# Start of the projection phase: batched loads of the first weight group, a new order of the opening DMAs, and a tighter Scalar and Vector schedule for the input norm and transposes

A Trainium2 kernel in raw Bass, reviewed for correctness before it was run.

## The reference

~~~python
import jax, jax.numpy as jnp
from jax import lax
import numpy as np
D_MODEL = 1024
BATCH = 1
SEQ = 1024
DEPTH = 1
D_MIX = D_MODEL
RET_HEADS = 8
RET_HEAD_DIM = 64
RET_WIDTH = RET_HEADS * RET_HEAD_DIM
RET_CHUNK = 128
ROPE_BASE = 10000.0
DSA_HEADS = 8
DSA_HEAD_DIM = 64
DSA_WIDTH = DSA_HEADS * DSA_HEAD_DIM
DSA_LATENT = 128
IDX_HEADS = 8
IDX_DIM = 64
IDX_TOPK_MAX = 256
Q_BLOCK = 128
PLE_DIM = 256
D_FF = -(-8 * D_MODEL // (3 * 256)) * 256
EPS = 1e-6
IN_COLS = 4 * RET_WIDTH + DSA_WIDTH + DSA_LATENT + IDX_HEADS * IDX_DIM + IDX_DIM + IDX_HEADS
kernel_name = "hymba_style_retention_dsa_hybrid"
def rms_norm(x, g):
    xf = x.astype(jnp.float32)
    y = xf * lax.rsqrt(jnp.mean(xf * xf, axis=-1, keepdims=True) + EPS)
    return (y * g.astype(jnp.float32)).astype(x.dtype)
def layer_norm(x, g, b):
    xf = x.astype(jnp.float32)
    mu = jnp.mean(xf, axis=-1, keepdims=True)
    var = jnp.mean(jnp.square(xf - mu), axis=-1, keepdims=True)
    y = (xf - mu) * lax.rsqrt(var + EPS)
    return (y * g.astype(jnp.float32) + b.astype(jnp.float32)).astype(x.dtype)
def rotate(x, positions):
    d = x.shape[-1]
    inv_freq = 1.0 / (ROPE_BASE ** (jnp.arange(0, d, 2, dtype=jnp.float32) / d))
    ang = positions.astype(jnp.float32)[:, :, None] * inv_freq
    cos = jnp.cos(ang)[:, :, None, :]
    sin = jnp.sin(ang)[:, :, None, :]
    xf = x.astype(jnp.float32)
    x1, x2 = xf[..., : d // 2], xf[..., d // 2:]
    return jnp.concatenate([x1 * cos - x2 * sin, x1 * sin + x2 * cos], axis=-1)
def retention_chunkwise(q, k, v):
    B, S, H, d = q.shape
    C = RET_CHUNK
    N = S // C
    log_g = jnp.log1p(-jnp.power(2.0, -5.0 - jnp.arange(H, dtype=jnp.float32)))
    q = q.astype(jnp.float32).reshape(B, N, C, H, d)
    k = (k.astype(jnp.float32) * (d ** -0.5)).reshape(B, N, C, H, d)
    v = v.astype(jnp.float32).reshape(B, N, C, H, d)
    i = jnp.arange(C, dtype=jnp.float32)
    diff = i[:, None] - i[None, :]
    decay = jnp.where(diff >= 0, jnp.exp(log_g[:, None, None] * jnp.maximum(diff, 0.0)), 0.0)
    scores = jnp.einsum('bnihd,bnjhd->bnhij', q, k) * decay
    intra = jnp.einsum('bnhij,bnjhe->bnihe', scores, v)
    zeta = jnp.exp(log_g[None, :] * (C - 1 - i)[:, None])
    kv = jnp.einsum('bnjhd,bnjhe->bnhde', k * zeta[None, None, :, :, None], v)
    chunk_decay = jnp.exp(log_g * C)[None, :, None, None]
    def step(R, kv_n):
        return chunk_decay * R + kv_n, R
    _, R_prev = lax.scan(step, jnp.zeros((B, H, d, d), jnp.float32), jnp.moveaxis(kv, 1, 0))
    R_prev = jnp.moveaxis(R_prev, 0, 1)
    xi = jnp.exp(log_g[None, :] * (i + 1.0)[:, None])
    cross = jnp.einsum('bnihd,bnhde->bnihe', q * xi[None, None, :, :, None], R_prev)
    return (intra + cross).reshape(B, S, H, d)
def dsa_sparse_attention(q_lat, c_kv, qi, ki, wi):
    B, S, H, C = q_lat.shape
    NB = S // Q_BLOCK
    topk = min(IDX_TOPK_MAX, S // 4)
    s_idx = jnp.arange(S)
    b_idx = jnp.arange(B)[:, None, None]
    def to_blocks(a):
        return jnp.moveaxis(a.reshape((B, NB, Q_BLOCK) + a.shape[2:]), 1, 0)
    def block(args):
        ql_b, qi_b, wi_b, start = args
        t = start + jnp.arange(Q_BLOCK)
        rel = jax.nn.relu(jnp.einsum('bthd,bsd->bths', qi_b, ki).astype(jnp.float32))
        iscore = jnp.einsum('bths,bth->bts', rel, wi_b.astype(jnp.float32))
        causal = s_idx[None, :] <= t[:, None]
        iscore = jnp.where(causal[None], iscore, -jnp.inf)
        _, sel = lax.top_k(iscore, topk)
        valid = sel <= t[None, :, None]
        kv_sel = c_kv[b_idx, sel]
        logits = jnp.einsum('bthc,btkc->bthk', ql_b, kv_sel).astype(jnp.float32)
        logits = jnp.where(valid[:, :, None, :], logits, -jnp.inf)
        probs = jax.nn.softmax(logits, axis=-1).astype(kv_sel.dtype)
        return jnp.einsum('bthk,btkc->bthc', probs, kv_sel)
    starts = jnp.arange(NB, dtype=jnp.int32) * Q_BLOCK
    o = lax.map(block, (to_blocks(q_lat), to_blocks(qi), to_blocks(wi), starts))
    return jnp.moveaxis(o, 0, 1).reshape(B, S, H, C)
def split_cols(proj):
    sizes = (RET_WIDTH,) * 4 + (DSA_WIDTH, DSA_LATENT, IDX_HEADS * IDX_DIM, IDX_DIM, IDX_HEADS)
    out, o = [], 0
    for sz in sizes:
        out.append(proj[..., o:o + sz])
        o += sz
    return out
def setup_inputs(seed: int = 0) -> dict:
    key = jax.random.key(seed)
    ks = jax.random.split(key, 24)
    f32 = jnp.float32
    def nrm(k, shape, fan_in):
        return jax.random.normal(k, shape, f32) * (fan_in ** -0.5)
    def gain(k, shape):
        return 1.0 + 0.02 * jax.random.normal(k, shape, f32)
    def bias(k, shape):
        return 0.02 * jax.random.normal(k, shape, f32)
    L = DEPTH
    x = jax.random.normal(ks[0], (BATCH, SEQ, D_MODEL), f32)
    p = jax.random.normal(ks[1], (DEPTH, BATCH, SEQ, PLE_DIM), f32)
    offsets = jax.random.randint(ks[2], (BATCH, 1), 0, 1024, dtype=jnp.int32)
    positions = offsets + jnp.arange(SEQ, dtype=jnp.int32)[None, :]
    return {
        "x": x,
        "p": p,
        "positions": positions,
        "pre_mix_g": gain(ks[3], (L, D_MODEL)),
        "w_in": nrm(ks[4], (L, D_MODEL, IN_COLS), D_MODEL),
        "ret_norm_g": gain(ks[5], (L, RET_HEADS, RET_HEAD_DIM)),
        "ret_norm_b": bias(ks[6], (L, RET_HEADS, RET_HEAD_DIM)),
        "kv_norm_g": gain(ks[7], (L, DSA_LATENT)),
        "idx_k_norm_g": gain(ks[8], (L, IDX_DIM)),
        "idx_k_norm_b": bias(ks[9], (L, IDX_DIM)),
        "w_uk": nrm(ks[10], (L, DSA_HEADS, DSA_HEAD_DIM, DSA_LATENT), DSA_HEAD_DIM),
        "w_uv": nrm(ks[11], (L, DSA_HEADS, DSA_LATENT, DSA_HEAD_DIM), DSA_LATENT),
        "w_out": nrm(ks[12], (L, D_MIX, D_MODEL), D_MIX),
        "post_mix_g": gain(ks[13], (L, D_MODEL)),
        "pre_ffn_g": gain(ks[14], (L, D_MODEL)),
        "w_ffn_gate": nrm(ks[15], (L, D_MODEL, D_FF), D_MODEL),
        "w_ffn_up": nrm(ks[16], (L, D_MODEL, D_FF), D_MODEL),
        "w_ffn_down": nrm(ks[17], (L, D_FF, D_MODEL), D_FF),
        "post_ffn_g": gain(ks[18], (L, D_MODEL)),
        "w_ple_up": nrm(ks[19], (L, PLE_DIM, D_MODEL), PLE_DIM),
        "w_ple_gate": nrm(ks[20], (L, D_MODEL, D_MODEL), D_MODEL),
        "ple_norm_g": gain(ks[21], (L, D_MODEL)),
    }
def reference(x, p, positions, pre_mix_g, w_in, ret_norm_g, ret_norm_b, kv_norm_g,
              idx_k_norm_g, idx_k_norm_b, w_uk, w_uv, w_out, post_mix_g, pre_ffn_g,
              w_ffn_gate, w_ffn_up, w_ffn_down, post_ffn_g, w_ple_up, w_ple_gate, ple_norm_g):
    B, S, _ = x.shape
    for i in range(DEPTH):
        h = rms_norm(x, pre_mix_g[i])
        proj = h @ w_in[i]
        r_q, r_k, r_v, r_g, a_q, a_c, i_q, i_k, i_w = split_cols(proj)
        rq = rotate(r_q.reshape(B, S, RET_HEADS, RET_HEAD_DIM), positions)
        rk = rotate(r_k.reshape(B, S, RET_HEADS, RET_HEAD_DIM), positions)
        rv = r_v.reshape(B, S, RET_HEADS, RET_HEAD_DIM)
        ry = retention_chunkwise(rq, rk, rv).astype(x.dtype)
        ry = layer_norm(ry, ret_norm_g[i], ret_norm_b[i]).reshape(B, S, RET_WIDTH)
        y_ret = jax.nn.silu(r_g) * ry
        aq = a_q.reshape(B, S, DSA_HEADS, DSA_HEAD_DIM)
        c_kv = rms_norm(a_c, kv_norm_g[i])
        q_lat = jnp.einsum('bshd,hdc->bshc', aq, w_uk[i]) * (DSA_HEAD_DIM ** -0.5)
        qi = i_q.reshape(B, S, IDX_HEADS, IDX_DIM)
        ki = layer_norm(i_k, idx_k_norm_g[i], idx_k_norm_b[i])
        wi = i_w * ((IDX_HEADS ** -0.5) * (IDX_DIM ** -0.5))
        o_lat = dsa_sparse_attention(q_lat, c_kv, qi, ki, wi)
        y_dsa = jnp.einsum('bshc,hcd->bshd', o_lat, w_uv[i]).reshape(B, S, DSA_WIDTH)
        mix = jnp.concatenate([y_ret, y_dsa], axis=-1) @ w_out[i]
        x = x + rms_norm(mix, post_mix_g[i])
        f = rms_norm(x, pre_ffn_g[i])
        f = (jax.nn.silu(f @ w_ffn_gate[i]) * (f @ w_ffn_up[i])) @ w_ffn_down[i]
        x = x + rms_norm(f, post_ffn_g[i])
        e = p[i] @ w_ple_up[i]
        gate = jax.nn.sigmoid(x @ w_ple_gate[i])
        x = x + rms_norm(gate * e, ple_norm_g[i])
    return x
_drawn_inputs = setup_inputs
def setup_inputs(seed=0):
    import zlib
    import numpy as np
    out = dict(_drawn_inputs(seed))
    spreads = {}
    factors = {'ret_norm_g': 20.082,
     'ret_norm_b': 19.814,
     'kv_norm_g': 5.943,
     'idx_k_norm_g': 3.347,
     'idx_k_norm_b': 3.91,
     'post_mix_g': 3.679,
     'pre_ffn_g': 3.819,
     'post_ffn_g': 19.524,
     'ple_norm_g': 23.85}
    for name, (base, spread) in spreads.items():
        noise = np.random.default_rng([zlib.crc32(name.encode()), seed]).standard_normal(out[name].shape)
        drawn = base * np.exp(spread * noise) if base else spread * noise
        out[name] = __import__('jax').numpy.asarray(drawn.astype(out[name].dtype))
    for name, factor in factors.items():
        out[name] = (out[name] * factor).astype(out[name].dtype)
    return out
~~~

## The kernel before

This version passed the check below.

Parts that the change does not touch are left out, as marked.

~~~python
from contextlib import ExitStack
import numpy as np
import concourse.bass as bass
from concourse import mybir
F32 = mybir.dt.float32
F32R = mybir.dt.float32r
I32 = mybir.dt.int32
ALU = mybir.AluOpType
ACT = mybir.ActivationFunctionType
AX = mybir.AxisListType
P = 128
S = 1024
D = 1024
RT = S // P
KT = D // P
H = 8
HD = 64
NP = H // 2
FF = 2816
FT = FF // P
PLE = 256
TOPK = 256
B0 = TOPK // P
C_RET, C_AQ, C_AC, C_IQ, C_IK, C_IW = 0, 2048, 2560, 2688, 3200, 3264
SMALL = P + HD + H
RW = 640
RV, RG_ = 2 * P, 4 * P
EPS = 1e-6
NONCAUSAL = -3.0e38
PICKED = -3.4e38
MASKED = -1.0e30
ROUNDS = TOPK // 8
UNROLL = 8
TWO_PI = 2.0 * np.pi
MAGIC = 12582912.0
PI_CAP = 3.1415925
def shape_tables():
# ... lines 38 to 41 left out
    return np.tile(inv_freq, (P, 1)), np.eye(P, dtype=np.float32), scales
# ... lines 43 to 47 left out
def build(nc, x, p, positions, pre_mix_g, w_in, ret_norm_g, ret_norm_b, kv_norm_g, idx_k_norm_g,
# ... lines 49 to 53 left out
    kb = 1024
    def sb(name, shape, at, dt=F32):
        return nc.alloc_sbuf_tensor_at(name, shape, dt, offset=base + int(at * kb))
    def sem(name):
        return nc.alloc_semaphore(name)
    TAB = sb("tab", [P, P], 0)
    ID = TAB[:, :]
    SML = sb("sml", [P, 256], 0.75)
    KVG = sb("kvg", [P, P], 1.75)
    IKG = sb("ikg", [P, HD], 2.25)
    IKB = sb("ikb", [P, HD], 2.5)
    INV = sb("inv", [P, 32], 2.75)
    COS = sb("cos", [P, RT, 32], 3)
    SIN = sb("sin", [P, RT, 32], 4)
    RT2 = sb("rt2", [P, 256], 5)
    TRI = sb("tri", [P, 2 * P], 6)
    WI = sb("wi", [P, RT, H], 7)
    M8 = sb("m8", [P, 8], 7.25)
    SCL = sb("scl", [P, RT, 2 * H], 7.5)
    POSI = sb("posi", [P, RT], 7.3125, I32)
    cols = {}
    at = 0
    for name, n in (("ss0", 8), ("v0", 8), ("rs0", 8), ("half", 16), ("ssn", 16), ("vn", 16), ("rsn", 16),
                    ("mu", 8), ("pos", 8), ("sum", 16), ("rsum", 16), ("nmax", 4), ("ssm", 8), ("vm", 8),
                    ("rsm", 8), ("ssf", 8), ("vf", 8), ("rsf", 8)):
        cols[name] = SML[:, at:at + n]
        at += n
    assert at <= 256
    XTH = sb("xth", [P, KT, S], 12, F32R)
    XTL = sb("xtl", [P, KT, S], 44, F32R)
    WBH = [sb(f"wbh{i}", [P, KT, 512], 76 + 32 * i, F32R) for i in range(2)]
    WBL = [sb(f"wbl{i}", [P, KT, 512], 92 + 32 * i, F32R) for i in range(2)]
    XN = [sb(f"xn{r}", [P, D], 148 + 4 * r if r < RT - 1 else 8) for r in range(RT)]
    RAW = [sb(f"raw{i}", [P, 512], 140 + 2 * i if i < 4 else 184.5 + 2 * i) for i in range(8)]
    QW = S - B0 * P
    QS = sb("qs", [P, H, QW], 148, F32R)
    AQ = sb("aq", [P, NP, S], 148)
    CKVT = sb("ckvt", [P, S], 164)
    CKV = sb("ckv", [P, RT, P], 8)
    sc_off = [sum(range(B0 + 1, b + 1)) * P for b in range(B0, RT)]
    SC = [sb(f"sc{b}", [P, (b + 1) * P], 176 + sc_off[b - B0] * 4 / kb) for b in range(B0, RT)]
    GIN = sb("gin", [P, D], 176)
    ANG = sb("ang", [P, RT, 32], 180)
    ANK = sb("ank", [P, RT, 32], 181)
    ANR = sb("anr", [P, RT, 32], 182)
    NTMP = sb("ntmp", [P, RT, P], 176)
    NXM = sb("nxm", [P, RT, HD], 184)
    KN = sb("kn", [P, RT, P], 186)
    KH = sb("kh", [P, S], 192.5, F32R)
    KL = sb("kl", [P, S], 196.5, F32R)
    AC = sb("ac", [P, RT, SMALL], 200.5)
    STG = [sb(f"stg{i}", [P, RW], 200.5 + 2.5 * i) for i in range(2)]
    RT1 = sb("rt1", [P, 256], 205.5)
    RP = [sb(f"rp{i}", [P, RT, RW], 108 + 20 * i) for i in range(2)]
    QKT = [sb("qkt0", [P, RT, 256], 60), sb("qkt1", [P, RT, 256], 24)]
    ST = [sb(f"st{i}", [P, 256], 36 + i) for i in range(3)]
    RST = [sb("rst0", [P, RT, P], 72), sb("rst1", [P, RT, P], 54)]
    O = [sb(f"o{i}", [P, RT, P], 42 + 4 * i) for i in range(2)]
    SGR = [sb("sgr0", [P, RT, P], 50), sb("sgr1", [P, RT, P], 172)]
    PT1 = sb("pt1", [P, RT, P], 20)
    Y = sb("y", [P, RT, P], 12)
    RG = sb("rg", [P, 512], 16)
    RB = sb("rb", [P, 512], 18)
    YRT = [sb(f"yrt{i}", [P, S], a) for i, a in enumerate((168, 192.5, 196.5, 200.5))]
    WO = sb("wo", [P, KT, D], 76)
    WUK = sb("wuk", [P, H, P], 64)
    WUV = sb("wuv", [P, H, P], 68)
    FTR = sb("ftr", [P, KT, S], 12)
    XR = [sb(f"xr{i}", [P, D], 44 + 4 * i) for i in range(2)]
    GPO = sb("gpo", [P, D], 52)
    GPF = sb("gpf", [P, D], 56)
    QL = [sb("ql0", [P, H, P], 108), sb("ql1", [P, H, P], 60)]
    LM = [sb(f"lm{i}", [P, S], 112 + 4 * i) for i in range(2)]
    PT = [sb(f"pt{i}", [P, S], 120 + 4 * i) for i in range(2)]
    OTS = [sb(f"ots{i}", [P, 512], 128 + 2 * i) for i in range(2)]
    YD = sb("yd", [P, 512], 132)
    YDT = sb("ydt", [P, NP, P], 134)
    MXS = sb("mxs", [P, D], 136)
    FN = sb("fn", [P, D], 140)
    JK = sb("jk", [P, D], 144)
    FTH = [sb(f"fth{i}", [P, KT, 512], a, F32R) for i, a in enumerate((148, 44))]
    FTL = sb("ftl", [P, KT, S], 12, F32R)
    WR0 = [sb(f"wrf{j}", [P, KT, P], a) for j, a in enumerate((72, 108))]
    RAWS = [sb(f"raws{i}", [P, 2, KT, P], a) for i, a in enumerate((60, 164))]
    WH = [sb(f"wh{i}", [P, 2, KT, P], 172 + 16 * i, F32R) for i in range(2)]
    WL = [sb(f"wl{i}", [P, 2, KT, P], 180 + 16 * i, F32R) for i in range(2)]
    SG = [sb("sg0", [P, 512], 204), sb("sg1", [P, 512], 10)]
    GH = [sb(f"gh{i}", [P, KT, P], a, F32R) for i, a in enumerate((68, 108))]
    GL = [sb(f"gl{i}", [P, KT, P], a, F32R) for i, a in enumerate((60, 164))]
    UH = [sb(f"uh{i}", [P, 4, P], a, F32R) for i, a in enumerate((72, 136))]
    UL = [sb(f"ul{i}", [P, 4, P], a, F32R) for i, a in enumerate((66, 170))]
    SS = [sb(f"ss{i}", [P, 4, 4, P], a) for i, a in enumerate((2, 188))]
    SSL = [sb(f"ssl{i}", [P, 4, 4, P], a, F32R) for i, a in enumerate((2, 188))]
    SSH = [sb(f"ssh{i}", [P, 4, 4, P], a, F32R) for i, a in enumerate((172, 196))]
    T_AT = {1: (76, 100), 2: (92, 120), 3: (84, 112), 4: (128, 140)}
    TS = {i: sb(f"ts{i}", [P, 4, 512], a[0]) for i, a in T_AT.items()}
    TL = {i: sb(f"tl{i}", [P, 4, 512], a[0], F32R) for i, a in T_AT.items()}
    TH = {i: sb(f"th{i}", [P, 4, 512], a[1], F32R) for i, a in T_AT.items()}
# ... lines 152 to 154 left out
    HBP = [sb(f"hbp{i}", [P, 2, 512], a) for i, a in enumerate((136, 108))]
    HBX = sb("hbx", [P, 4, S], 12)
    HB = [[HBX[:, 2 * j:2 * j + 2, 512:S] for j in range(2)],
          [sb(f"hb{j}", [P, 2, 512], 180 + 4 * j)[:, :, :] for j in range(2)]]
    WT = {b: sb(f"wt{b}", [P, 512], a) for b, a in ((11, 10), (12, 46), (21, 50), (22, 74))}
    RING = ((60, 62, 64, 66), (172, 174, 176, 178), (2, 4, 6, 8), (68, 70, 72, 168), (188, 190, 192, 194),
            (196, 198, 200, 202))
    RWA = [sb(f"ra{i}", [P, 512], a[0]) for i, a in enumerate(RING)]
    RWB = [sb(f"rb{i}", [P, 512], a[1]) for i, a in enumerate(RING)]
    AL = [sb(f"al{i}", [P, 512], a[0], F32R) for i, a in enumerate(RING)]
    BL = [sb(f"bl{i}", [P, 512], a[1], F32R) for i, a in enumerate(RING)]
    AH = [sb(f"ah{i}", [P, 512], a[2], F32R) for i, a in enumerate(RING)]
    BH = [sb(f"bh{i}", [P, 512], a[3], F32R) for i, a in enumerate(RING)]
    FO = sb("fo", [P, 2, RT, 512], 12)
    FO0 = sb("fo0", [P, RT, 512], 28)
    FO1 = sb("fo1", [P, RT, 512], 12)
    WG = sb("wg", [P, KT, 2, D], 76, F32R)
    WGR = sb("wgr", [P, KT, 2, D], 76)
    WUR = sb("wur", [P, 2, D], 156)
    WUH = sb("wuh", [P, 2, D], 148, F32R)
    WUL = sb("wul", [P, 2, D], 156, F32R)
    PTR = sb("ptr", [P, 2, S], 180)
    PTH = sb("pth", [P, 2, S], 44, F32R)
    PTL = sb("ptl", [P, 2, S], 52, F32R)
    XS = [[sb(f"xs{i}{j}", [P, 512], a) for j, a in enumerate(b)] for i, b in enumerate(((164, 166), (10, 74)))]
    X2H = [sb(f"x2h{i}", [P, KT, P], a, F32R) for i, a in enumerate((180, 196))]
    X2L = [sb(f"x2l{i}", [P, KT, P], a, F32R) for i, a in enumerate((184, 200))]
    GPF2 = sb("gpf2", [P, D], 140)
    GPL = sb("gpl", [P, D], 144)
    UU = [sb("uu0", [P, D], 172), sb("uu1", [P, D], 176)]
    SGG = sb("sgg", [P, D], 2)
    JK2 = sb("jk2", [P, 512], 204)
    JF = sb("jf", [P, D], 6)
    SMF = sb("smf", [P, 64], 206.25)
    PS = ctx.enter_context(nc.psum_tensor("ps", [P, 8 * 512], F32))
    def bank(i, n=512):
        return PS[:, 512 * i:512 * i + n]
    names = """a_sq v_var p_rs v_xn t_xt a_xh v_xl v_ang a_trig a_whi v_qlo a_kh v_kl p_wlo t_unit a_ev
        v_link p_link v_nrm p_nrs v_kn v_ac t_nt a_nt t_ix a_rl v_acc p_caus v_mask p_tri p_rot
        t_rb a_rb t_sc a_st p_st t_ro a_o a_silu p_zero v_lnv p_lnr v_y t_yr a_yrt
        t_lg v_lm a_ex t_tp a_tp t_pv a_ots t_ms a_ms v_ms a_mss v_mv p_mr v_x1 a_fss v_fv p_fr v_fn
        a_fth v_ftl v_ts v_tl v_ws v_hs v_wt move_wt a_gh v_gl t_gu a_sg v_ht a_dhh v_dhl t_dn a_fo v_fo
        a_wgh v_wgl a_pth v_ptl a_sqs v_wv p_wr v_x2 t_x2 a_x2h v_x2l t_gt t_em a_sig v_u v_uv p_ur
        v_out load_cd load_tab load_pos load_const load_gin load_gain load_wuk load_wo
        load_retg load_pn st_x1""".split()
    s = {n: sem(n) for n in names}
    load_x = [sem(f"load_x{i}") for i in range(RT)]
    load_raw = [sem(f"load_raw{i}") for i in range(8)]
    st_ret = [sem(f"st_ret{i}") for i in range(2)]
    st_out = [sem(f"st_out{i}") for i in range(2)]
    load_rp = [[sem(f"load_rp{i}{h}") for h in "ab"] for i in range(2)]
    load_xr = [sem(f"load_xr{i}") for i in range(2)]
    load_wr = [sem(f"load_wr{i}") for i in range(2)]
    load_dr = [sem(f"load_dr{i}") for i in range(6)]
    st_h = [sem(f"st_h{i}") for i in range(2)]
    load_wg = [sem(f"load_wg{i}") for i in range(2)]
    load_xs = [sem(f"load_xs{i}") for i in range(2)]
    NCH = 7
    block = ctx.enter_context(nc.Block())
    def pair(j, n=1024):
        return PS[:, 1024 * j:1024 * j + n]
    def raw_slot(n):
        return n if n < KT else n % 4
    def raw_count(n):
        return 32 + (16 * ((n - KT) // 4 + 1) if n >= KT else 0)
    def width(c):
        return SMALL if c == 0 else 512
    def unit_width(g):
        return 512 - B0 * P if KT <= g < KT + 4 else width(g // KT)
    IX0, ITEMS, PER = 2 * KT, (RT - B0) * H, 3
    def items(g):
        return range(max(0, (g - IX0) * PER), min(ITEMS, (g - IX0 + 1) * PER)) if g >= IX0 else range(0)
    EARLY, BETWEEN = 22, 2
    BESIDE = {0: 0, 1: 8, 2: 10, 3: 12, 4: 13, 5: 13, 6: 14}
    ROUND_HEADS = (3, 4, 3, 4, 3, 4, 4, 3, 0, 5, 7, 2, 1, 5)
    beside = [(RT - 3, n) for n in range(EARLY + 2 * BETWEEN, ROUNDS)]
    beside += [(b, n) for b in (RT - 2, RT - 1) for n in range(ROUNDS)]
    assert sum(BESIDE.values()) == len(beside)
    assert all(sum(BESIDE[i] for i in range(b)) >= sum(c[0] <= b for c in beside) for b in range(RT - 3, RT))
    def rounds_beside(t):
        b, h = divmod(t, H)
        return ROUND_HEADS[:BESIDE.get(b, 0)].count(h)
    HALF = (slice(0, HD), slice(HD, P))
    def query_cols(g):
        return slice(0, 512 - B0 * P) if g < KT + 4 else slice(512 - B0 * P, S - B0 * P)
    KEYS_AT = KT + 5
    LAST = NCH * KT
    YR_LAG = 3
    RAHEAD = 3
    RO_LAG = 2
    STEPS = RT * H
    ADD_LAG, SQ_LAG, FV_LAG, FN_LAG, FT_LAG = 7, 8, 9, 10, 11
    TAIL = FT_LAG + 1
    YR_STEP = {1: NP - 2, 9: NP - 1}
    def at_block(t, lag):
        b, h = divmod(t - lag, H)
        return b if h == H - 1 and 0 <= b < RT else None
    def ret_pair_due(n):
        hp, r = divmod(n - YR_LAG, RT)
# ... lines 254 to 281 left out
    ROWS_IN_TURN = (4, 5, 6, 7, 0, 1, 2, 3)
# ... lines 283 to 285 left out
    PROLOGUE = ((0, 0), (1, 0), (0, 1), (1, 1))
    G0 = 2
    PRODUCTS = (1, 6, 5, 7, 2, 4, 3)
# ... lines 289 to 305 left out
    GU_ALL = gu_at(FT - 1, 3)
    FH = FT // 2
# ... lines 308 to 314 left out
        return 64 * (phi // 2) + 64
    ROW_SUMS_AT = {2 * phi + 2: phi for phi in range(1, FH - 1)}
    WT_ORDER = tuple(range(FH - 2)) + (FH - 1, FH - 2)
    WT_AT = dict(zip(list(range(3, 2 * FH - 2, 2)) + [2 * FH - 2, 2 * FH - 1], WT_ORDER))
    def wt_landed(phi):
        return 128 * WT_ORDER.index(phi) + 64
    def wt_stored(phi):
        return 128 * WT_ORDER.index(phi) + 128
    DOWN = (1, 6, 2, 7, 5, 4, 3)
    DSTEPS = len(DOWN) * FH
    DRING = 6
    DOWN_ROWS = {1: ("h", 0, 0), 6: ("sum", 0, 0), 2: ("h", FH, 0), 7: ("sum", 0, 1), 5: ("sum", 1, 1),
                 4: ("h", FH, 1), 3: ("sum", 1, 0)}
    DOWN_COLS = {1: ("w", 0, 0), 6: ("sum", 2, 0), 2: ("w", FH, 0), 7: ("sum", 1, 0), 5: ("sum", 0, 0),
                 4: ("sum", 3, 0), 3: ("w", FH, 1)}
    DOWN_BANK = {1: 0, 2: 0, 5: 0, 3: 0, 6: 4, 7: 4, 4: 4}
    def last_step(m):
        return FH * (DOWN.index(m) + 1) - 1
    def dn_at(n):
        return n + 1 + 3 * ((n + 1) // FH)
    def acc_at(m, r):
        return dn_at(last_step(m) - 1) + r + 1
    GATE_STEP = tuple(8 + 5 * k for k in range(KT))
    def store_out(sp, i):
        r = ROWS_IN_TURN[i]
        sp.wait_ge(s["v_out"], i + 1)
        sp.dma_start(out[0, r * P:(r + 1) * P, :], UU[i % 2][:, :]).then_inc(st_out[i % 2], 16)
    @block.sync
    def _(sp):
        x_t = x.rearrange("b (r p) d -> p (b r) d", p=P)
        def row_gain(dst, g, sm):
            sp.dma_start(dst[:, :], g[0:1, :].to_broadcast([P, g.shape[1]])).then_inc(s[sm], 16)
        def proj_weights(n):
            c, k = divmod(n, KT)
            if n >= KT:
                before = n - KT if n < KT + 4 else n - 4
                sp.wait_ge(s["a_whi"], before + 1)
                sp.wait_ge(s["p_wlo"], before + 1)
            dst, sm = RAW[raw_slot(n)], load_raw[raw_slot(n)]
            w = w_in[0, k * P:(k + 1) * P, :]
            if c == 1:
                sp.dma_start(dst[:, :], w[:, C_IQ:C_IQ + 512]).then_inc(sm, 16)
            elif c == 0:
                sp.dma_start(dst[:, 0:P], w[:, C_AC:C_AC + P]).then_inc(sm, 16)
                sp.dma_start(dst[:, P:SMALL], w[:, C_IK:C_IK + HD + H]).then_inc(sm, 16)
            elif c == 6:
                sp.dma_start(dst[:, :], w[:, C_AQ:C_AQ + 512]).then_inc(sm, 16)
            else:
                src = w[:, 0:4 * 512].rearrange("p (g c) -> p g c", g=4)[:, :, (c - 2) * P:(c - 1) * P]
                sp.dma_start(dst[:, :].rearrange("p (g c) -> p g c", g=4), src).then_inc(sm, 16)
        def store_retention(n):
            hp, r = divmod(n, RT)
            sp.wait_ge(s["p_rot"], n + 1)
            sp.dma_start(ret_dram[hp, r * P:(r + 1) * P, :], STG[n % 2][:, :]).then_inc(st_ret[n % 2], 16)
        sp.dma_start(XN[0][:, :], x_t[:, 0, :]).then_inc(load_x[0], 16)
        row_gain(GIN, pre_mix_g, "load_gin")
        sp.dma_start(TAB[:, :], small_tab).then_inc(s["load_tab"], 16)
        sp.dma_start(SCL[:, :, :], scale_tab).then_inc(s["load_cd"], 16)
        for n in range(4):
            proj_weights(n)
        sp.dma_start(XN[1][:, :], x_t[:, 1, :]).then_inc(load_x[1], 16)
        for n in range(4, KT):
            proj_weights(n)
        for r in range(2, 5):
            sp.dma_start(XN[r][:, :], x_t[:, r, :]).then_inc(load_x[r], 16)
        with nc.allow_non_contiguous_dma(reason="1024 positions, once"):
            sp.dma_start(POSI[:, :], positions[0].rearrange("(r p) -> p r", p=P)).then_inc(s["load_pos"], 16)
        sp.dma_start(INV[:, :], inv_freq).then_inc(s["load_pos"], 16)
        for r in range(5, RT):
            sp.dma_start(XN[r][:, :], x_t[:, r, :]).then_inc(load_x[r], 16)
        row_gain(KVG, kv_norm_g, "load_const")
        row_gain(IKG, idx_k_norm_g, "load_const")
        row_gain(IKB, idx_k_norm_b, "load_const")
        for g in range(-4, LAST):
            if g + 12 < LAST:
                proj_weights(g + 12)
            if 0 <= g - 17 < NP * RT:
                store_retention(g - 17)
        sp.wait_ge(s["t_unit"], 6 * RT)
        for hp in range(NP):
            for i in range(2):
                sp.wait_ge(st_ret[i], 16 * 4 * (hp + 1))
            if hp == 1:
                sp.wait_ge(s["t_unit"], LAST)
            for half in range(2):
                rows = slice(half * RT // 2, (half + 1) * RT // 2)
                if hp >= 2:
                    sp.wait_ge(s["a_silu"], hp - 1)
                    sp.wait_ge(s["t_ro"], RT * (hp - 2) + (half + 1) * RT // 2)
                sp.dma_start(RP[hp % 2][:, rows, :], ret_dram[hp].rearrange("(r p) c -> p r c", p=P)[:, rows, :])\
                  .then_inc(load_rp[hp % 2][half], 16)
            if hp == 1:
                for dst, g in ((RG, ret_norm_g), (RB, ret_norm_b)):
                    sp.dma_start(dst[:, :], g[0:1].rearrange("a h d -> a (h d)").to_broadcast([P, 512]))\
                      .then_inc(s["load_retg"], 16)
                sp.dma_start(WO[:, :, :], w_out[0].rearrange("(k p) d -> p k d", p=P)).then_inc(s["load_wo"], 16)
        sp.wait_ge(s["p_zero"], 6)
        for h in range(H):
            j = HD * (h % 2)
            sp.dma_start(WUK[j:j + HD, h, :], w_uk[0, h]).then_inc(s["load_wuk"], 16)
            sp.dma_start(WUV[:, h, j:j + HD], w_uv[0, h]).then_inc(s["load_wuk"], 16)
        sp.wait_ge(s["v_y"], NP)
        row_gain(GPO, post_mix_g, "load_gain")
        row_gain(GPF, pre_ffn_g, "load_gain")
        for b in range(2):
            sp.dma_start(XR[b][:, :], x_t[:, b, :]).then_inc(load_xr[b], 16)
        def gate_up(g):
            for j, w in enumerate((w_ffn_gate, w_ffn_up)):
                src = w[0].rearrange("(k p) f -> p k f", p=P)[:, :, tile_of(g) * P:(tile_of(g) + 1) * P]
                sp.dma_start(RAWS[g % 2][:, j, :, :], src).then_inc(load_wr[g % 2], 16)
        for b in range(RT):
# ... lines 426 to 435 left out
            if b + 2 < RT:
                sp.wait_ge(s["st_x1"], 16 * (b + 1))
                sp.wait_ge(s["a_fss"], b + 1)
                sp.wait_ge(s["v_fn"], b + 1)
                sp.dma_start(XR[b % 2][:, :], x_t[:, b + 2, :]).then_inc(load_xr[b % 2], 16)
        sp.wait_ge(s["t_ms"], len(ms_use))
        sp.wait_ge(s["v_lm"], STEPS)
# ... lines 443 to 446 left out
        def load_down_blocks(phi):
            before = WT_ORDER.index(phi)
            sp.wait_ge(s["move_wt"], 128 * before)
            if before == 0:
                sp.wait_ge(s["v_ht"], len(PROLOGUE))
                sp.wait_ge(s["t_gu"], len(PROLOGUE))
# ... lines 453 to 520 left out
    def _(pe):
# ... lines 522 to 526 left out
        def row_transposes(r):
# ... lines 528 to 530 left out
            for k in range(KT):
                m = pe.transpose(pair(1 + r % 2)[:, k * P:(k + 1) * P], XN[r][:, k * P:(k + 1) * P], ID)
            m.then_inc(s["t_xt"], 1)
        def key_transposes():
# ... lines 535 to 552 left out
        def unit(g):
# ... lines 554 to 562 left out
            for k in range(KT):
                if todo and k in (1, 4, 7):
                    indexer_scores(todo.pop(0))
                if u == 0:
                    pe.wait_ge(s["p_wlo"], c * KT + k + 1)
                if c in (1, 6):
                    m, half = u % 4, u // 4
# ... lines 570 to 891 left out
                pe.wait_ge(s["v_ptl"], 2)
                pe.wait_ge(s["v_fo"], 20)
            else:
                pe.wait_ge(s["v_u"], i)
            r = ROWS_IN_TURN[i]
            rs = slice(r * P, (r + 1) * P)
            for dh in range(2):
                ds = slice(dh * 512, (dh + 1) * 512)
                for k in range(2):
                    m = mm3(pair(1)[:, ds], PTH[:, k, rs], PTL[:, k, rs], WUH[:, k, ds], WUL[:, k, ds], k == 0, k == 1)
            m.then_inc(s["t_em"], 1)
        for n in range(DSTEPS):
            down(n)
            if n in (DSTEPS - 3, DSTEPS - 2):
                x2_transposes(n - (DSTEPS - 3))
        for i in range(RT):
            gate(i)
            embed(i)
            if i + 2 < RT:
                x2_transposes(i + 2)
    @block.scalar
    def _(act):
        sc = nc.scalar
        def square(r):
            act.wait_ge(load_x[r], 16)
            if r:
                act.wait_ge(s["a_sq"], r)
            sc.activation(pair(3), XN[r][:, :], ACT.Square, accum_out=cols["ss0"][:, r:r + 1]).then_inc(s["a_sq"], 1)
        def x_hi(r):
            act.wait_ge(s["t_xt"], r + 1)
            sc.copy(XTH[:, :, r * P:(r + 1) * P], pair(1 + r % 2).rearrange("p (k c) -> p k c", k=KT))\
              .then_inc(s["a_xh"], 1)
        def w_hi(n):
            c, k = divmod(n, KT)
            act.wait_ge(load_raw[raw_slot(n)], raw_count(n))
            if k == 0 and c >= 2:
                act.wait_ge(s["t_unit"], KT * (c - 1))
            w = width(c)
            sc.copy(WBH[c % 2][:, k, 0:w], RAW[raw_slot(n)][:, 0:w]).then_inc(s["a_whi"], 1)
        def evacuate(g):
            c, u = divmod(g, KT)
            act.wait_ge(s["t_unit"], g + 1)
            o = bank(g % 2)
            m, half = u % 4, u // 4
            if c == 1:
                for h, j in enumerate(HALF):
                    ins = sc.copy(QS[j, 2 * m + h, query_cols(g)], bank(g % 2, unit_width(g))[j, :])
            elif c == 6:
                ins = sc.copy(AQ[:, m, half * 512:(half + 1) * 512], o)
            elif c == 0:
                ins = sc.copy(AC[:, u, :], o[:, 0:SMALL])
            else:
                n, hp = g - 2 * KT, c - 2
                if n == 0:
                    act.wait_ge(s["p_zero"], 2)
                    act.wait_ge(s["load_cd"], 16)
                if n >= 2:
                    act.wait_ge(st_ret[n % 2], 16 * (n // 2))
                for j in range(4):
                    c0 = H * (j // 2) + 2 * hp + j % 2
                    col = SCL[:, n % RT, c0:c0 + 1]
                    sc.activation(STG[n % 2][:, j * HD:(j + 1) * HD], o[:, j * HD:(j + 1) * HD], ACT.Copy, scale=col)
                v01 = STG[n % 2][:, RV:RV + 384].rearrange("p (h c) -> p h c", h=2)[:, :, 0:HD]
                sc.copy(v01, o[:, 2 * P:3 * P].rearrange("p (h c) -> p h c", h=2))
                ins = sc.copy(STG[n % 2][:, RG_:RG_ + P], o[:, 3 * P:4 * P])
            ins.then_inc(s["a_ev"], 1)
        for r in range(RT + 5):
            if r < RT:
                square(r)
            if 2 <= r < RT + 2:
                x_hi(r - 2)
            if r < 4:
                w_hi(2 * r)
                w_hi(2 * r + 1)
            elif r < RT + 4:
                w_hi(r + 4)
            if r >= 5:
                evacuate(r - 5)
        act.wait_ge(s["v_ang"], 1)
        sc.activation(SIN[:, :, :], ANR[:, :, :], ACT.Sin).then_inc(s["a_trig"], 1)
        sc.activation(COS[:, :, :], ANK[:, :, :], ACT.Sin).then_inc(s["a_trig"], 1)
        for g in range(KT, 2 * KT):
            w_hi(g + KT)
            evacuate(g)
            if g == KEYS_AT:
                act.wait_ge(s["t_nt"], 1)
                sc.copy(KH[:, :], pair(1)).then_inc(s["a_kh"], 1)
        def relu_scores(n):
            o = pair(1 + n % 2, (B0 + n // H + 1) * P)
            act.wait_ge(s["t_ix"], n + 1)
            sc.activation(o, o, ACT.Relu).then_inc(s["a_rl"], 1)
        for g in range(2 * KT, LAST):
            for n in items(g):
                relu_scores(n)
            if g + KT < LAST:
                w_hi(g + KT)
            evacuate(g)
        def read_pair_bank(n):
            hp, r = divmod(n, RT)
            act.wait_ge(s["t_rb"], n + 1)
            if r == 0 and hp < 2:
                act.wait_ge(s["p_zero"], 3 + hp)
            if r == 0 and hp >= 2:
                act.wait_ge(s["t_ro"], RT * (hp - 1))
            ins = sc.copy(QKT[hp % 2][:, r, :], bank(n % 2, 2 * P))
# ... lines 997 to 1326 left out
    def _(dve):
        v = nc.vector
        made = [0]
        def link(ins):
            made[0] += 1
            ins.then_inc(s["v_link"], 1)
            dve.wait_ge(s["v_link"], made[0])
        def norm_x(r):
            if r == 0:
                dve.wait_ge(s["load_gin"], 16)
            dve.wait_ge(s["p_rs"], r + 1)
            v.scalar_tensor_tensor(XN[r][:, :], XN[r][:, :], cols["rs0"][:, r:r + 1], GIN[:, :], ALU.mult, ALU.mult)\
             .then_inc(s["v_xn"], 1)
        def x_lo(r):
            dve.wait_ge(s["a_xh"], r + 1)
            rs = slice(r * P, (r + 1) * P)
            v.tensor_tensor(XTL[:, :, rs], pair(1 + r % 2).rearrange("p (k c) -> p k c", k=KT),
                            XTH[:, :, rs].bitcast(F32), ALU.subtract).then_inc(s["v_xl"], 1)
        def query_lo(g):
            dve.wait_ge(s["a_ev"], g + 1)
            for h, (j, i) in enumerate(zip(HALF, HALF[::-1])):
                q = QS[:, 2 * (g % 4) + h, query_cols(g)]
                ins = v.tensor_tensor(q[i, :], bank(g % 2, unit_width(g))[j, :], q[j, :].bitcast(F32), ALU.subtract)
            ins.then_inc(s["v_qlo"], 1)
        def rotation_angles():
            c1, c2, c3 = cody_waite()
            dve.wait_ge(s["load_pos"], 32)
            link(v.tensor_copy(cols["pos"], POSI[:, :]))
            inv_b = INV[:, :].unsqueeze(1).to_broadcast([P, RT, 32])
            link(v.tensor_tensor(ANG[:, :, :], cols["pos"].unsqueeze(2).to_broadcast([P, RT, 32]), inv_b, ALU.mult))
            link(v.tensor_scalar(ANK[:, :, :], ANG[:, :, :], 1.0 / TWO_PI, MAGIC, ALU.mult, ALU.add))
            link(v.tensor_scalar(ANK[:, :, :], ANK[:, :, :], MAGIC, None, ALU.subtract))
            flat = [a[:, :, :].rearrange("p r c -> p (r c)") for a in (ANG, ANK, ANR)]
            link(v.scalar_tensor_tensor(flat[2], flat[1], -c1, flat[0], ALU.mult, ALU.add))
            link(v.scalar_tensor_tensor(flat[2], flat[1], -c2, flat[2], ALU.mult, ALU.add))
            link(v.scalar_tensor_tensor(flat[2], flat[1], -c3, flat[2], ALU.mult, ALU.add))
            link(v.tensor_scalar(flat[0], flat[2], np.pi / 2, None, ALU.add))
            link(v.tensor_scalar(flat[1], flat[0], np.pi, TWO_PI, ALU.is_gt, ALU.mult))
            link(v.tensor_tensor(flat[1], flat[0], flat[1], ALU.subtract))
            link(v.tensor_scalar(flat[1], flat[1], PI_CAP, -PI_CAP, ALU.min, ALU.max))
            v.tensor_scalar(flat[2], flat[2], PI_CAP, -PI_CAP, ALU.min, ALU.max).then_inc(s["v_ang"], 1)
        for r in range(RT + 2):
            if r < RT:
                dve.wait_ge(s["a_sq"], r + 1)
                v.tensor_scalar(cols["v0"][:, r:r + 1], cols["ss0"][:, r:r + 1], 1.0 / D, EPS, ALU.mult, ALU.add)\
                 .then_inc(s["v_var"], 1)
            if 1 <= r <= RT:
                norm_x(r - 1)
            if r >= 2:
                x_lo(r - 2)
            if r == RT:
                rotation_angles()
        def over(col, n):
            return col.unsqueeze(2).to_broadcast([P, RT, n])
        def rows(g, n):
            return g[:, :].unsqueeze(1).to_broadcast([P, RT, n])
        ac, ak = AC[:, :, 0:P], AC[:, :, P:P + HD]
        def key_norms(step):
            if step == 0:
                dve.wait_ge(s["a_ev"], KT)
                dve.wait_ge(s["a_trig"], 2)
                dve.wait_ge(s["load_const"], 48)
                link(v.tensor_reduce(cols["mu"], ak, AX.X, ALU.add))
                link(v.tensor_scalar(cols["mu"], cols["mu"], 1.0 / HD, None, ALU.mult))
                link(v.tensor_tensor(NXM[:, :, :], ak, over(cols["mu"], HD), ALU.subtract))
            elif step == 1:
                link(v.tensor_tensor(NTMP[:, :, 0:HD], NXM[:, :, :], NXM[:, :, :], ALU.mult))
                link(v.tensor_reduce(cols["ssn"][:, 8:16], NTMP[:, :, 0:HD], AX.X, ALU.add))
                link(v.tensor_tensor(NTMP[:, :, :], ac, ac, ALU.mult))
            elif step == 2:
                link(v.tensor_reduce(cols["ssn"][:, 0:8], NTMP[:, :, :], AX.X, ALU.add))
                v.tensor_scalar(cols["vn"][:, 0:8], cols["ssn"][:, 0:8], 1.0 / P, EPS, ALU.mult, ALU.add)
                v.tensor_scalar(cols["vn"][:, 8:16], cols["ssn"][:, 8:16], 1.0 / HD, EPS, ALU.mult, ALU.add)\
                 .then_inc(s["v_nrm"], 1)
                link(v.tensor_scalar(WI[:, :, :], AC[:, :, P + HD:SMALL], H ** -0.5 * HD ** -0.5, None, ALU.mult))
            elif step == 3:
                dve.wait_ge(s["p_nrs"], 1)
                link(v.tensor_tensor(NXM[:, :, :], NXM[:, :, :], over(cols["rsn"][:, 8:16], HD), ALU.mult))
                link(v.tensor_tensor(NXM[:, :, :], NXM[:, :, :], rows(IKG, HD), ALU.mult))
            elif step == 4:
                v.tensor_tensor(KN[:, :, 0:HD], NXM[:, :, :], rows(IKB, HD), ALU.add)
                v.tensor_tensor(KN[:, :, HD:P], NXM[:, :, :], rows(IKB, HD), ALU.add).then_inc(s["v_kn"], 1)
            elif step == 5:
                link(v.tensor_tensor(CKV[:, :, :], ac, over(cols["rsn"][:, 0:8], P), ALU.mult))
                v.tensor_tensor(CKV[:, :, :], CKV[:, :, :], rows(KVG, P), ALU.mult).then_inc(s["v_ac"], 1)
# ... lines 1412 to 1510 left out
        def read_head_values(g):
# ... lines 1512 to 1518 left out
            v.tensor_tensor(YD[:, half * 256:(half + 1) * 256].rearrange("p (h e) -> p h e", h=4),
                            bank(7, 256).rearrange("p (h e) -> p h e", h=4),
                            cols["rsum"][:, c:c + 4].unsqueeze(2).to_broadcast([P, 4, HD]), ALU.mult)\
             .then_inc(s["v_ms"], 1)
        def variance(dst, src, b, n, after, sig):
            dve.wait_ge(s[after], b + 1)
            v.tensor_scalar(cols[dst][:, b:b + 1], cols[src][:, b:b + 1], 1.0 / n, EPS, ALU.mult, ALU.add)\
             .then_inc(s[sig], 1)
        def scale_mix(b):
# ... lines 1528 to 1562 left out
        EARLY_COLS, LATE_COLS = slice(0, 384), slice(384, 512)
# ... lines 1564 to 1773 left out
        def read_sum(m, r):
            dve.wait_ge(s["t_dn"], acc_at(m, r))
            o = bank(DOWN_BANK[m] + r)
            if m in (6, 7):
                dve.wait_ge(s["a_fo"], r + 1)
                dst, other = FO[:, 1, r if m == 6 else 4 + r, :], FO[:, 0, 4 + r, :]
                if m == 6:
                    dve.wait_ge(st_h[0], sums_stored(FH - 1))
            elif m == 5:
                dve.wait_ge(s["v_fo"], 4 + r + 1)
                dst = other = FO[:, 1, 4 + r, :]
            elif m == 4:
                dve.wait_ge(s["v_fo"], 4 + r + 1)
                dst = other = FO[:, 0, 4 + r, :]
            else:
                dve.wait_ge(s["v_fo"], r + 1)
                dst = other = FO[:, 1, r, :]
            v.tensor_tensor(dst, o, other, ALU.add).then_inc(s["v_fo"], 1)
        def out_variance(i):
            r = ROWS_IN_TURN[i]
# ... lines 1794 to 1870 left out
    def _(pool):
        g_ = nc.gpsimd
        made = [0]
        def link(ins):
            made[0] += 1
            ins.then_inc(s["p_link"], 1)
            pool.wait_ge(s["p_link"], made[0])
        def rsqrt(dst, src):
            n = src.shape[1]
            return g_.tensor_tensor(dst, src, cols["half"][:, 0:n], ALU.pow)
        def w_lo(n):
            c, k = divmod(n, KT)
            w = width(c)
            pool.wait_ge(s["a_whi"], n + 1)
            g_.tensor_tensor(WBL[c % 2][:, k, 0:w], RAW[raw_slot(n)][:, 0:w], WBH[c % 2][:, k, 0:w].bitcast(F32),
                             ALU.subtract).then_inc(s["p_wlo"], 1)
        link(g_.memset(cols["half"], -0.5))
        for r in range(RT):
# ... lines 1889 to 1974 left out
_INS = ["x", "p", "positions", "pre_mix_g", "w_in", "ret_norm_g", "ret_norm_b", "kv_norm_g", "idx_k_norm_g",
        "idx_k_norm_b", "w_uk", "w_uv", "w_out", "post_mix_g", "pre_ffn_g", "w_ffn_gate", "w_ffn_up",
        "w_ffn_down", "post_ffn_g", "w_ple_up", "w_ple_gate", "ple_norm_g"]
def kernel(**inputs):
# ... lines 1979 to 1983 left out
    for name, a in [(n, inputs[n]) for n in _INS] + [("inv_freq", inv_freq), ("small_tab", small), ("scale_tab", scales)]:
# ... lines 1985 to 1988 left out
        args.append(nc.dram_tensor(f"in_{name}", a.shape, mybir.dt.from_np(a.dtype), kind="ExternalInput").ap())
    args.append(nc.dram_tensor("out_0", (1, S, D), F32, kind="ExternalOutput").ap())
    args.append(nc.dram_tensor("x1_rows", (S, D), F32, kind="Internal").ap())
    args.append(nc.dram_tensor("ret_rows", (NP, S, RW), F32, kind="Internal").ap())
    args.append(nc.dram_tensor("hidden_rows", (FT, P, 2, S // 2), F32, kind="Internal").ap())
    args.append(nc.dram_tensor("hidden_sums", (FT // 2, 2, P, 2, S // 2), F32, kind="Internal").ap())
    args.append(nc.dram_tensor("down_sums", (FT // 2, 4, P, D // 2), F32, kind="Internal").ap())
# ... lines 1996 to 1999 left out
~~~

## The change

The change shortens the start of the kernel. The eight row blocks of the first weight group are fetched by two pairs of larger DMAs into `RAW0`, which lies over the eight `RAW` slots, and the activation rows are issued earlier among them. Each row is normalised in the same Vector trip that computes its variance, and the Scalar engine splits the transposed row one trip sooner. Later weight groups keep the four-slot ring, whose semaphores now count only that ring.

~~~diff
--- before.py
+++ after.py
@@ -84,8 +84,9 @@
     WBH = [sb(f"wbh{i}", [P, KT, 512], 76 + 32 * i, F32R) for i in range(2)]
     WBL = [sb(f"wbl{i}", [P, KT, 512], 92 + 32 * i, F32R) for i in range(2)]
     XN = [sb(f"xn{r}", [P, D], 148 + 4 * r if r < RT - 1 else 8) for r in range(RT)]
     RAW = [sb(f"raw{i}", [P, 512], 140 + 2 * i if i < 4 else 184.5 + 2 * i) for i in range(8)]
+    RAW0 = [sb(f"raw0{j}", [P, 4, 512], a) for j, a in enumerate((140, 192.5))]
     QW = S - B0 * P
     QS = sb("qs", [P, H, QW], 148, F32R)
     AQ = sb("aq", [P, NP, S], 148)
     CKVT = sb("ckvt", [P, S], 164)
@@ -198,9 +199,10 @@
         v_out load_cd load_tab load_pos load_const load_gin load_gain load_wuk load_wo
         load_retg load_pn st_x1""".split()
     s = {n: sem(n) for n in names}
     load_x = [sem(f"load_x{i}") for i in range(RT)]
-    load_raw = [sem(f"load_raw{i}") for i in range(8)]
+    load_raw = [sem(f"load_raw{i}") for i in range(4)]
+    load_w0 = [sem(f"load_w0{i}") for i in range(2)]
     st_ret = [sem(f"st_ret{i}") for i in range(2)]
     st_out = [sem(f"st_out{i}") for i in range(2)]
     load_rp = [[sem(f"load_rp{i}{h}") for h in "ab"] for i in range(2)]
     load_xr = [sem(f"load_xr{i}") for i in range(2)]
@@ -215,9 +217,9 @@
         return PS[:, 1024 * j:1024 * j + n]
     def raw_slot(n):
         return n if n < KT else n % 4
     def raw_count(n):
-        return 32 + (16 * ((n - KT) // 4 + 1) if n >= KT else 0)
+        return 16 * ((n - KT) // 4 + 1)
     def width(c):
         return SMALL if c == 0 else 512
     def unit_width(g):
         return 512 - B0 * P if KT <= g < KT + 4 else width(g // KT)
@@ -345,19 +347,15 @@
         def row_gain(dst, g, sm):
             sp.dma_start(dst[:, :], g[0:1, :].to_broadcast([P, g.shape[1]])).then_inc(s[sm], 16)
         def proj_weights(n):
             c, k = divmod(n, KT)
-            if n >= KT:
-                before = n - KT if n < KT + 4 else n - 4
-                sp.wait_ge(s["a_whi"], before + 1)
-                sp.wait_ge(s["p_wlo"], before + 1)
+            before = n - KT if n < KT + 4 else n - 4
+            sp.wait_ge(s["a_whi"], before + 1)
+            sp.wait_ge(s["p_wlo"], before + 1)
             dst, sm = RAW[raw_slot(n)], load_raw[raw_slot(n)]
             w = w_in[0, k * P:(k + 1) * P, :]
             if c == 1:
                 sp.dma_start(dst[:, :], w[:, C_IQ:C_IQ + 512]).then_inc(sm, 16)
-            elif c == 0:
-                sp.dma_start(dst[:, 0:P], w[:, C_AC:C_AC + P]).then_inc(sm, 16)
-                sp.dma_start(dst[:, P:SMALL], w[:, C_IK:C_IK + HD + H]).then_inc(sm, 16)
             elif c == 6:
                 sp.dma_start(dst[:, :], w[:, C_AQ:C_AQ + 512]).then_inc(sm, 16)
             else:
                 src = w[:, 0:4 * 512].rearrange("p (g c) -> p g c", g=4)[:, :, (c - 2) * P:(c - 1) * P]
@@ -365,24 +363,29 @@
         def store_retention(n):
             hp, r = divmod(n, RT)
             sp.wait_ge(s["p_rot"], n + 1)
             sp.dma_start(ret_dram[hp, r * P:(r + 1) * P, :], STG[n % 2][:, :]).then_inc(st_ret[n % 2], 16)
-        sp.dma_start(XN[0][:, :], x_t[:, 0, :]).then_inc(load_x[0], 16)
+        def first_weights(j):
+            w = w_in[0, j * 512:(j + 1) * 512, :].rearrange("(k p) c -> p k c", p=P)
+            sp.dma_start(RAW0[j][:, :, 0:P], w[:, :, C_AC:C_AC + P]).then_inc(load_w0[j], 16)
+            sp.dma_start(RAW0[j][:, :, P:SMALL], w[:, :, C_IK:C_IK + HD + H]).then_inc(load_w0[j], 16)
+        def load_row(r):
+            sp.dma_start(XN[r][:, :], x_t[:, r, :]).then_inc(load_x[r], 16)
+        load_row(0)
         row_gain(GIN, pre_mix_g, "load_gin")
+        load_row(1)
         sp.dma_start(TAB[:, :], small_tab).then_inc(s["load_tab"], 16)
+        first_weights(0)
+        load_row(2)
+        first_weights(1)
+        for r in range(3, 5):
+            load_row(r)
         sp.dma_start(SCL[:, :, :], scale_tab).then_inc(s["load_cd"], 16)
-        for n in range(4):
-            proj_weights(n)
-        sp.dma_start(XN[1][:, :], x_t[:, 1, :]).then_inc(load_x[1], 16)
-        for n in range(4, KT):
-            proj_weights(n)
-        for r in range(2, 5):
-            sp.dma_start(XN[r][:, :], x_t[:, r, :]).then_inc(load_x[r], 16)
         with nc.allow_non_contiguous_dma(reason="1024 positions, once"):
             sp.dma_start(POSI[:, :], positions[0].rearrange("(r p) -> p r", p=P)).then_inc(s["load_pos"], 16)
         sp.dma_start(INV[:, :], inv_freq).then_inc(s["load_pos"], 16)
         for r in range(5, RT):
-            sp.dma_start(XN[r][:, :], x_t[:, r, :]).then_inc(load_x[r], 16)
+            load_row(r)
         row_gain(KVG, kv_norm_g, "load_const")
         row_gain(IKG, idx_k_norm_g, "load_const")
         row_gain(IKB, idx_k_norm_b, "load_const")
         for g in range(-4, LAST):
@@ -922,9 +925,12 @@
             sc.copy(XTH[:, :, r * P:(r + 1) * P], pair(1 + r % 2).rearrange("p (k c) -> p k c", k=KT))\
               .then_inc(s["a_xh"], 1)
         def w_hi(n):
             c, k = divmod(n, KT)
-            act.wait_ge(load_raw[raw_slot(n)], raw_count(n))
+            if c == 0:
+                act.wait_ge(load_w0[k // 4], 32)
+            else:
+                act.wait_ge(load_raw[raw_slot(n)], raw_count(n))
             if k == 0 and c >= 2:
                 act.wait_ge(s["t_unit"], KT * (c - 1))
             w = width(c)
             sc.copy(WBH[c % 2][:, k, 0:w], RAW[raw_slot(n)][:, 0:w]).then_inc(s["a_whi"], 1)
@@ -957,10 +963,10 @@
             ins.then_inc(s["a_ev"], 1)
         for r in range(RT + 5):
             if r < RT:
                 square(r)
-            if 2 <= r < RT + 2:
-                x_hi(r - 2)
+            if 1 <= r < RT + 1:
+                x_hi(r - 1)
             if r < 4:
                 w_hi(2 * r)
                 w_hi(2 * r + 1)
             elif r < RT + 4:
@@ -1369,12 +1375,12 @@
             if r < RT:
                 dve.wait_ge(s["a_sq"], r + 1)
                 v.tensor_scalar(cols["v0"][:, r:r + 1], cols["ss0"][:, r:r + 1], 1.0 / D, EPS, ALU.mult, ALU.add)\
                  .then_inc(s["v_var"], 1)
-            if 1 <= r <= RT:
-                norm_x(r - 1)
             if r >= 2:
                 x_lo(r - 2)
+            if r < RT:
+                norm_x(r)
             if r == RT:
                 rotation_angles()
         def over(col, n):
             return col.unsqueeze(2).to_broadcast([P, RT, n])
~~~

## The check

The check is the build for the chip, then a run in the instruction-level simulator with its race detector on. The run must end, and the outputs must be finite and agree with the reference within bounds. The ways it can end:

A. it passes
B. a data race: two accesses to the same memory (SBUF, PSUM or DRAM) that nothing orders, a PSUM bank conflict among them
C. a semaphore race: a wait that different increments can meet, or an increment or clear that is not ordered with a wait and can change what the wait sees
D. deadlock or hang: instructions wait on each other for ever, whether the build finds the cycle, the simulator stops, or the run times out
E. NaN or inf turns up in an output or on the way
F. wrong values: finite, but they differ from the reference by more than the check allows
G. a read of memory that was never written or still holds another tile's data, or an access out of bounds
H. the build refuses the kernel: no space, an operand or instruction that the hardware rules do not allow, or a check of the builder such as low-precision accumulation
I. the chip stops the program with an error

## The review, before the run

**Aliasing of RAW0 and RAW.** `RAW0[j]` is `[P, 4, 512]` fp32 (8 KiB) at 140 and 192.5. `RAW[0..3]` sit at 140, 142, 144, 146, and `RAW[4..7]` at 192.5 to 198.5. So `RAW0[j][:, q, :]` is exactly `RAW[4*j+q]`. The ranges end at 148, where `XN[0]` starts, and at 200.5, where `AC` starts.

**Layout of the load.** `w_in[0, j*512:(j+1)*512, :]` viewed `(k p) c -> p k c` gives row `(4j+k)*128+p`, the old row for block `4j+k`. Columns 0:128 come from `C_AC` and 128:200 from `C_IK`, ending at 3272, the width of `w_in`. On both sides the partition is dim 0 and the last dim is contiguous. Columns 200:512 stay unwritten, but `w_hi` and `w_lo` read only `0:width(0)`, which is 200.

**load_w0 counts.** Each has two DMAs of 16, and the wait is `load_w0[k // 4], 32`. Only the full sum meets it, so both transfers have landed. The Pool's `w_lo(n)` is ordered behind it by `a_whi >= n+1`.

**load_raw counts.** `proj_weights` starts at `g + 12 = 8`, so only n >= 8 reaches `load_raw`, on slots 0 to 3. `raw_count(8)` is 16 and `raw_count(12)` is 32, matching one DMA per use. The first-group branch of `w_hi` never indexes `load_raw`.

**Slot reuse.** `proj_weights(8)` overwrites `RAW[0]` after `a_whi >= 1` and `p_wlo >= 1`. `w_hi(0)` itself waited for all of `load_w0[0]`, so no `RAW0[0]` DMA is still in flight. For n = 12, `before` is 8, as earlier. `RAW[4..7]` are not reused until `KH`/`KL`, after the first units.

**Vector order.** Trip r is now variance(r), `x_lo(r-2)`, `norm_x(r)`.
- `norm_x(r)` needs `p_rs >= r+1`. Its variance was issued in the same trip, so the Pool can answer.
- `x_lo(r-2)` needs `a_xh >= r-1`. That comes from Scalar trip r-1, which needs the transposes of row r-2 and `norm_x(r-2)`, two Vector trips back. No cycle there.
- The in-place write of `XN[r]` follows `square(r)` through `a_sq`, `v_var` and `p_rs`.
- `x_lo(6)`, `rotation_angles` and `x_lo(7)` keep their relative order.

**PSUM pairs 1 and 2.** Transposes of row r overwrite the pair read by `x_hi(r-2)` and `x_lo(r-2)`. Engines meeting in one bank and quadrant would be a collision by the PSUM page of the Trainium skill. `x_lo(r-2)` still precedes `norm_x(r)`. A tensor-engine wait on either `v_xl` or `v_xn` therefore protects the pair as before.

**Scalar order, the place of least trust.** `x_hi(r-1)` now precedes `w_hi` and `evacuate(r-5)` in trip r. `w_hi(7)` in trip 3 now stands behind the transposes of row 2; before, it stood behind those of row 1. `unit(0)` needs `p_wlo` at 8, so the tensor engine must issue row 2's transposes before `unit(0)`.

The old schedule paired `x_hi(r-2)` with `evacuate(r-5)`, which points to units three rows behind the transposes. With that lag, `unit(0)` comes after row 2, or row 3 if transposes lead the trip, and no cycle forms. A lag of two with transposes first also works. A lag of one would deadlock. The tensor loop is not shown.

Unit g needs `evacuate(g-2)` from Scalar trip g+3, behind `x_hi(g+2)`. The same lag satisfies this.

**Pool.** `w_lo(2i)` needs Scalar trip i, which now needs the reciprocal root of row i-1. A Pool loop that handles row r together with blocks 2r and 2r+1 gives no cycle.

**DMA order.** `SCL` is issued later but is guarded by `load_cd` in `evacuate`. `TAB` keeps its own semaphore. No opening load waits on anything.

**Names and numerics.** `raw00`, `raw01`, `load_w00` and `load_w01` collide with no visible name. The arithmetic is unchanged.

Chances: A 90%, B 3%, C 1%, D 4%, E 0.3%, F 0.7%, G 0.5%, H 0.4%, I 0.1%.

Forecast: A

## The result

The version read memory that it had not written, or went out of bounds.

~~~text
RuntimeError: Attempt to read data for sbuf tensor raw0_77 (id: 34) accessed memory that's potentially conflicting with
  - raw00_85 (line 56, 
~~~

## The repair

A later version passed the same check. Against the failing version:

~~~diff
--- before.py
+++ after.py
@@ -78,20 +78,20 @@
                     ("rsm", 8), ("ssf", 8), ("vf", 8), ("rsf", 8)):
         cols[name] = SML[:, at:at + n]
         at += n
     assert at <= 256
     XTH = sb("xth", [P, KT, S], 12, F32R)
     XTL = sb("xtl", [P, KT, S], 44, F32R)
     WBH = [sb(f"wbh{i}", [P, KT, 512], 76 + 32 * i, F32R) for i in range(2)]
     WBL = [sb(f"wbl{i}", [P, KT, 512], 92 + 32 * i, F32R) for i in range(2)]
     XN = [sb(f"xn{r}", [P, D], 148 + 4 * r if r < RT - 1 else 8) for r in range(RT)]
-    RAW = [sb(f"raw{i}", [P, 512], 140 + 2 * i if i < 4 else 184.5 + 2 * i) for i in range(8)]
     RAW0 = [sb(f"raw0{j}", [P, 4, 512], a) for j, a in enumerate((140, 192.5))]
+    RAW = [RAW0[i // 4][:, i % 4, :] for i in range(8)]
     QW = S - B0 * P
     QS = sb("qs", [P, H, QW], 148, F32R)
     AQ = sb("aq", [P, NP, S], 148)
     CKVT = sb("ckvt", [P, S], 164)
     CKV = sb("ckv", [P, RT, P], 8)
     sc_off = [sum(range(B0 + 1, b + 1)) * P for b in range(B0, RT)]
     SC = [sb(f"sc{b}", [P, (b + 1) * P], 176 + sc_off[b - B0] * 4 / kb) for b in range(B0, RT)]
     GIN = sb("gin", [P, D], 176)
     ANG = sb("ang", [P, RT, 32], 180)
~~~

## Why

**The fault.** The first weight group is written under one tensor name and read under another. The change adds `RAW0 = [sb(f"raw0{j}", [P, 4, 512], a) ...]` at offsets 140 and 192.5, while `RAW` keeps its own eight allocations. For i < 4, `RAW[i]` starts at 140 + 2i. For i >= 4 it starts at 184.5 + 2i, so `RAW[4]` starts at 192.5. The two sets cover the same bytes, but the simulator sees them as separate tensors.

**The order of events.**
- `first_weights(0)` writes columns 0:200 of each block through `RAW0[0]`, the tensor named `raw00`. Its two DMAs bring `load_w0[0]` to 32.
- In trip 0 of the Scalar engine's opening loop, `w_hi(0)` passes `act.wait_ge(load_w0[k // 4], 32)`.
- It then copies from `RAW[raw_slot(n)][:, 0:w]`, which is `RAW[0]`, the tensor named `raw0`.
- Nothing has written through `RAW[0]` yet. The only DMA that does so is in `proj_weights`, first with n = 8, and that call waits for `a_whi` to reach 1, the increment `w_hi(0)` itself makes.

So the bytes belong to `raw00` when `raw0` is read, and the simulator refuses this read of bytes that belong to another tensor. The numbers in the message fit: the eight `RAW` tensors are allocated in a row, and `RAW0[0]` comes next. If `raw0_77` is the first, `raw7` takes 84 and `raw00` takes 85, as in `raw00_85`. `w_lo(0)` reads the same `RAW[0]`, but it waits for `a_whi >= 1`, so it cannot come first.

Overlapping allocations are not refused in themselves. The version before, which passed, already had `KH` at 192.5 over `RAW[4]` and `FN` at 140 over `RAW[0]`.

**The repair.** The separate `RAW` allocations go, and `RAW = [RAW0[i // 4][:, i % 4, :] for i in range(8)]` makes each slot a view of the tensor the DMA writes. Reads by `w_hi` and `w_lo`, and the later writes by `proj_weights`, now all name `raw00` or `raw01`. `RAW` is now defined after `RAW0` because it refers to it.

No address, wait or instruction order changes. The repair therefore does not change which data is read; it gives the simulator one owner for those bytes. That answers the refusal by stating a relation that was already true, and no ordering fault showed behind it: the repaired version passed the whole check with the race detector on.

The rest of the change has nothing to do with the fault: the DMA order, the counts of `load_w0` and `load_raw`, the Scalar move to `x_hi(r - 1)`, and the Vector move of `norm_x`. All of it stands in the passing version.

**Not settled.** The message is cut off after `line 56,` and does not name the reading instruction. That it is `w_hi(0)` follows from the waits. Reading `RAW0[k // 4][:, k % 4, 0:w]` for the first group in both `w_hi` and `w_lo` may also do, if the simulator tracks the owner byte by byte (not run).

## On a chip

Most likely only the checker objects. The two names have equal start addresses, and `w_hi` waits for both DMAs of its half, so a chip would read the loaded weights. This rests on the offsets and waits in the code; no chip run is shown.

## The review in hindsight

The step that went wrong is the first: "So `RAW0[j][:, q, :]` is exactly `RAW[4*j+q]`." The byte arithmetic was right, and the review took equal addresses to be enough for a legal read. It never asked whether the tensor being read had been written through its own handle.

The layout paragraph did consider unwritten memory, noting that columns 200:512 stay unwritten and are not read. That too was judged by bytes, not by tensors, and G was left at 0.5%.

Two lines would have shown it before any run. `first_weights` writes `RAW0[j][:, :, 0:P]`, and `w_hi` reads `RAW[raw_slot(n)][:, 0:w]`. Listing the writers of `RAW[0]` gives `proj_weights` alone, first called with n = 8, after the read. The review had noted that first call under `load_raw` counts without drawing this conclusion.

Its place of least trust, the Scalar order against the tensor loop, was sound: the same order is in the passing version.

## What to carry to other kernels

When a change batches loads into a larger tensor laid over existing smaller ones, list for every read the last write through the same tensor, not just to the same address. Here the simulator refused a read through a handle whose bytes had been written through a different allocation, although the addresses and waits were right. Allocate once and make the smaller slots views of the large tensor, so that writer and reader share an owner.
